# A change to a kernel

A Trainium2 kernel in Tile. Each change is traced through the code before it is run; then its result is given, and at the end why.

## The inputs

From the reference program:

~~~python
D_MODEL = 1024
BATCH = 1
SEQ = 256
DEPTH = 1
DEC_BATCH = 8
DEC_SEQ = 4
PAST_LEN = 2048
PAGE_SIZE = 128
D_CONV = D_MODEL // 2
CONV_WIDTH = 31
D_SSM = D_MODEL // 2
SSM_GROUP = 16
SSM_GROUPS = D_SSM // SSM_GROUP
SSM_STATE = 64
N_EXPERTS = 32
TOP_K = 4
D_FF = D_MODEL
SWIGLU_LIMIT = 7.0
SWIGLU_ALPHA = 1.702
DT_MIN = 1e-3
DT_MAX = 1e-1
LN_EPS = 1e-5
DN_ALPHA = (2 * DEPTH) ** 0.25
DN_BETA = (8 * DEPTH) ** -0.25
IN_COLS = 2 * D_CONV + D_SSM + 2 * D_MODEL
kernel_name = "gated_conv_s5_moe_decoder_step"
_first_inputs = setup_inputs
_narrow_inputs = setup_inputs
~~~

The reference program's inputs, by name, type and shape:

~~~text
x_prompt: float32 [1, 256, 1024]
x_sample: float32 [8, 4, 1024]
state_conv: float32 [1, 8, 30, 512]
state_ssm_re: float32 [1, 8, 32, 64]
state_ssm_im: float32 [1, 8, 32, 64]
c_prompt: float32 [1, 1024]
c_sample: float32 [8, 1024]
w_ada: float32 [1, 1024, 6144]
b_ada: float32 [1, 6144]
w_in: float32 [1, 1024, 3584]
b_in: float32 [1, 3584]
w_dw: float32 [1, 31, 512]
b_dw: float32 [1, 512]
conv_ln_g: float32 [1, 512]
conv_ln_b: float32 [1, 512]
w_pw: float32 [1, 512, 1024]
b_pw: float32 [1, 1024]
lam_re: float32 [1, 32, 64]
lam_im: float32 [1, 32, 64]
log_dt: float32 [1, 32]
b_re: float32 [1, 32, 64, 16]
b_im: float32 [1, 32, 64, 16]
c_re: float32 [1, 32, 16, 64]
c_im: float32 [1, 32, 16, 64]
d_skip: float32 [1, 32, 16]
w_sv: float32 [1, 512, 1024]
b_sv: float32 [1, 1024]
w_sg: float32 [1, 512, 1024]
b_sg: float32 [1, 1024]
w_out: float32 [1, 1024, 1024]
b_out: float32 [1, 1024]
ln1_g: float32 [1, 1024]
ln1_b: float32 [1, 1024]
w_router: float32 [1, 1024, 32]
b_router: float32 [1, 32]
w1: float32 [1, 32, 1024, 2048]
b1: float32 [1, 32, 2048]
w2: float32 [1, 32, 1024, 1024]
b2: float32 [1, 32, 1024]
ln2_g: float32 [1, 1024]
ln2_b: float32 [1, 1024]
~~~

## The kernel

This version passes the check below. Parts that the changes do not touch are left out, as marked.

~~~python
import concourse.bass as bass
from concourse import mybir
F32 = mybir.dt.float32
I32 = mybir.dt.int32
U32 = mybir.dt.uint32
BF16 = mybir.dt.bfloat16
F32R = mybir.dt.float32r
AF = mybir.ActivationFunctionType
ALU = mybir.AluOpType
PSUM = bass.MemoryType.PSUM
P = 128
LEAD, KEEP = 2, 4
ON = {"B00": "V", "B01": "V", "B20": "V", "B21": "V", "B31": "V", "C10": "V", "C11": "V", "C20": "V", "C21": "V", "C30":
      "V", "C31": "V", "C40": "V", "C41": "V", "H2": "G", "L11": "V", "M0": "G", "M1": "G", "M2": "G", "R00": "V", "R01": "G",
      "R11": "G", "R21": "G", "R31": "G", "T00": "V", "T01": "A", "T02": "V", "T03": "A", "T10": "V", "T11": "A", "T20": "V",
      "T21": "A", "T30": "V", "T32": "V", "U01": "A", "U02": "V", "U03": "V", "U11": "A", "U12": "V", "U22": "V", "U23": "V",
      "U30": "G", "U32": "V", "W0": "V", "W2": "V", "W4": "V", "a0": "G", "a2": "G", "b01": "V", "b02": "V", "b03": "V", "b11":
      "V", "b20": "V", "b21": "V", "b22": "V", "b23": "V", "b30": "G", "b32": "G", "b33": "V", "g2": "G", "l2": "G", "l5": "G",
      "l6": "G", "m5": "V", "m7": "V", "n31": "G", "n33": "G", "n51": "G", "o0": "V", "o2": "V", "o3": "V", "o6": "V", "o7": "V",
      "p2": "G", "p6": "G", "pw4": "V", "q10": "G", "q11": "G", "q12": "G", "q15": "G", "q2": "G", "q5": "G", "q9": "G", "s1":
      "G", "sg2": "G", "sv0": "G", "x0": "V", "x1": "V", "x2": "V", "x3": "V", "y00": "A", "y10": "A", "y12": "A", "y21": "V",
      "y22": "A", "y31": "V", "z0": "V", "z1": "V", "z2": "V", "z3": "V", "z4": "V", "z6": "V"}
ORDER = """C3 w0 C2 C0 W0 C1 s0 s1 w1 W1 s2 w2 W2 s3 U0 g0 U1 U3 U2 w3 m t C4 a0 D3 W3 S0 r m D1 S1 S2 L0 D1 R0 L1 R1 m m g1 R2 a1 T m
# ... lines 24 to 27 left out
MED = {"hh0": 0, "mg0": 0, "hh1": 1, "mg1": 1, "cb": 2, "mgh0": 2, "cs": 3, "mgh1": 3, "bb": 4, "H0": 4, "ge": 4, "sq": 4,
       "vh": 4, "xsq0": 4, "H1": 5, "yh": 5, "xa0": 5, "zs": 6, "rs": 6, "xa1": 6, "U": 7, "sv2": 7,
       "xsq1": 7, "b1m": 2, "v": 8, "hm0": 8, "scr": 7, "r4": 9, "yx": 9, "hm1": 9}
SBUF = 212 * 1024 - 4352
MAGIC = 12582912.0
TWO_PI = 6.283185
ALPHA = 2.0 ** 0.25
EPS = 1e-5
ENG = mybir.EngineType
NE = 32
NB = 9
TAIL = 0
class Mem:
    def __init__(self, nc, size):
        nc.alloc_sbuf_tensor("sbuf", (P, size // 4), F32, side="right")
        self.nc, self.base, self.size, self.n = nc, nc.sbuf_top, size, 0
    def at(self, off, shape, dt, name):
        self.n += 1
        return self.nc.alloc_sbuf_tensor_at(f"{name}.{self.n}", list(shape), dt, offset=self.base + off)[:]
class Region:
    def __init__(self, mem, lo, hi):
        self.mem, self.lo, self.hi, self.tags = mem, lo, hi, {}
    def take(self, size):
        o = self.lo
        self.lo += -(-size // 32) * 32
        assert self.lo <= self.hi, (self.lo, self.hi)
        return o
    def reserve(self, tag, size, bufs=1):
        if tag not in self.tags:
            self.tags[tag] = [self.take(size) for _ in range(bufs)]
        return self.tags[tag]
    def tile(self, shape, dt, name, tag=None, bufs=1):
        size = 2 if dt == BF16 else 4
        for n in shape[1:]:
            size *= n
        o = self.reserve(tag or name, size, bufs)
        o.append(o.pop(0))
        return self.mem.at(o[-1], shape, dt, name)
class Slots:
    def __init__(self, mem, offs, words):
        self.mem, self.ready, self.words, self.held = mem, list(offs), words, {}
    def get(self, name, at=0):
        assert self.ready and name not in self.held, (name, list(self.held))
        self.held[name] = self.ready.pop(self.ready.index(at) if at else 0)
        return self.view(name, name)
    def view(self, name, new, lo=0, n=None):
        return self.mem.at(self.held[name] + 4 * lo, (P, n or self.words), F32, new)
    def free(self, *names):
        self.ready += [self.held.pop(n) for n in names]
def front(tc, A, O, cst, wr, mo, ms, fp, pm, hp, hl, h2, comb, posm, cnt, modd, rsc, b1h):
# ... lines 78 to 80 left out
    def psum(name, bufs=4, tag="mm"):
        return pm.tile([P, 512], F32, tag=tag, bufs=bufs, name=name)
    def tr(name):
        return psum(name, 3, "tr")
    def small(shape, name, dt=F32, r=fp):
        return r.tile(shape, dt, name)
    o = fp.take(2240)
    early, late = (Region(fp.mem, o, o + 2240) for _ in range(2))
    def med(name, shape=(4, 288), low=None):
        n = 1
        for d in shape:
            n *= d
        t = (ms.view(name, low) if low else ms.get(name, mo[MED[name]]))[:, 0:n]
        if len(shape) == 2:
            return t.rearrange("p (a b) -> p a b", a=shape[0])
        return t.rearrange("p (a b c) -> p a b c", a=shape[0], b=shape[1])
    def part(name, new, i, n):
        return ms.view(name, f"{new}{i}", 288 * n * i, 288 * n).rearrange("p (a b) -> p a b", a=n)
    def h512(name):
        return fp.tile([P, 512], F32, tag="sg", bufs=2, name=name)
    def split(x, hi, lo, e=nc.vector):
        nc.scalar.copy(hi.bitcast(F32R), x)
        e.tensor_tensor(lo.bitcast(F32R), x, hi, op=ALU.subtract)
    def on(key, least="V"):
        return {"V": V, "G": g, "A": nc.scalar}[ON.get(key, least)]
    def cp(key, out, in_, least="A"):
        e = on(key, least)
        (e.copy if e is nc.scalar else e.tensor_copy)(out, in_)
    def wsplit(name, x, half, k, e):
        hi = fp.tile([P, 1024], F32, tag="hi", bufs=3, name=f"{name}h{half}")
        lo = wr.view(name, f"{name}l{half}", 1024 * half, 1024)
        split(x[:, 1024 * half:1024 * half + 1024], hi, lo, e)
        return [y.rearrange("p (k n) -> p k n", k=k) for y in (hi, lo)]
    def mm3(out, w, x, ks=None, late=False):
        n = len(w)
        for k in ks or range(n):
            (wh, wl), (xh, xl) = ([a.bitcast(F32R) for a in p] for p in (w[k], x[k]))
            nc.tensor.matmul(out, wh, xh, start=k == 0, stop=False)
            nc.tensor.matmul(out, wh, xl, start=False, stop=False)
            if not late:
                nc.tensor.matmul(out, wl, xh, start=False, stop=k == n - 1)
        for k in range(n) if late else ():
            nc.tensor.matmul(out, w[k][1].bitcast(F32R), x[k][0].bitcast(F32R), start=False, stop=k == n - 1)
    def tp(out, in_):
        n = in_.shape[0]
        nc.tensor.transpose(out, in_, ident[0:n, 0:n])
    q = nc.scalar
    g = nc.gpsimd
    V = nc.vector
# ... lines 130 to 133 left out
    def load_ada0(k):
        wada.append(slot(f"wada0_{k}"))
        nc.sync.dma_start(wada[k], A["w_ada"][0, k * P:(k + 1) * P, 0:2048])
# ... lines 137 to 149 left out
    for nm, w in (("b_ada", 48), ("b_in", 28), ("b_dw", 4), ("conv_ln_g", 4), ("conv_ln_b", 4), ("b_pw", 8),
                  ("b_sv", 8), ("b_sg", 8), ("b_out", 8), ("ln1_g", 8), ("ln1_b", 8)):
# ... lines 152 to 157 left out
    def vcol(n, j):
        return vt[:, off[n] + j:off[n] + j + 1]
    def vcols(n, k=8):
        return vt[:, off[n]:off[n] + k]
# ... lines 162 to 168 left out
    def mod_k(ps, k, w):
        for c in range(4):
            nc.tensor.matmul(ps[32 * c:32 * c + 32, :], cT[:, k, :], w[:, c * 512:c * 512 + 512],
                             start=k == 0, stop=k == 7, tile_position=(0, 32 * c))
    def mod_end(gi, m):
        pt = tr(f"tm{gi}")
        for i in range(4):
            tp(pt[:, i * P:i * P + P], m[:, i * P:i * P + P])
        o = small([P, 16, 9], f"md{gi}")
        tt(o.rearrange("p (c i) s -> p c i s", c=4), pt.rearrange("p (i c s) -> p c i s", i=4, c=4)[:, :, :, 0:9],
           vt[:, 16 * gi:16 * gi + 16].rearrange("p (c i) -> p c i", c=4).unsqueeze(3).to_broadcast([P, 4, 4, 9]), op=ALU.add)
        return o
# ... lines 181 to 197 left out
    def frac(x, tmp):
        V.tensor_scalar(tmp, x, MAGIC, None, op0=ALU.add)
        V.tensor_scalar(tmp, tmp, MAGIC, None, op0=ALU.subtract)
        tt(x, x, tmp, op=ALU.subtract)
# ... lines 202 to 235 left out
    def bc16(x):
        return x.unsqueeze(2).to_broadcast([P, 16, 16])
# ... lines 238 to 243 left out
    Q = [slot("Qre").rearrange("p (a s c) -> p a s c", a=16, s=4),
# ... lines 245 to 255 left out
    G = ((slice(0, 64), slice(0, 16)), (slice(64, 128), slice(16, 32)))
# ... lines 257 to 278 left out
    H = [med(f"H{i}", (16, 73)) for i in range(2)]
# ... lines 280 to 282 left out
    W = [slot(f"W{i}").rearrange("p (a q) -> p a q", a=16) for i in range(2)]
    def w_tr(n, ps):
        i, j = n // 4, n % 4
        for a in range(4):
            tp(ps[:, a * P:a * P + P], Q[i][:, 4 * j + a].rearrange("p s c -> p (s c)"))
        return n, ps
    def w_out(n, ps):
        i, j = n // 4, n % 4
        cp(f"W{n}", W[i][:, 4 * j:4 * j + 4], ps.rearrange("p (a q) -> p a q", a=4))
# ... lines 292 to 314 left out
        for nm in ORDER:
# ... lines 316 to 331 left out
    for nm in ORDER:
# ... lines 333 to 344 left out
    loaded, kept = {}, [0]
    def pump(n=None, b=None):
        while loads and (len(wr.ready) > KEEP or n and (n, b) not in loaded):
            m, i = loads.pop(0)
            t = loaded[m, i] = slot(f"{m}{i}")
            nc.sync.dma_start(t, A[m][i] if m != "w_ada" else A[m][0, i % 8 * P:(i % 8 + 1) * P, i // 8 * 2048:(i // 8 + 1) * 2048])
        return loaded.get((n, b))
    ws, todo, half = {}, iter(halves), {}
    def ahead(n=1):
        for _ in range(n):
            x = next(todo, None)
            if x:
                nm, n_, b, h, k = x
                ws[nm] = wsplit(f"{n_}{b}", pump(n_, b), h, k, on(nm, "G" if nm[0] in "po" else "V")) + [f"{n_}{b}"]
    def used(j):
        n = ws.pop(j)[2]
        half[n] = half.get(n, 0) + 1
        if half[n] == 2:
            wr.free(n)
# ... lines 364 to 393 left out
    steps = mod_steps()
    def proj(nm, x=hx, ps=None, ks=None):
        ps = ps or psum(f"z{nm}")
        h, l, _ = ws[nm]
        mm3(ps[:, 0:288], [(h[:, k], l[:, k]) for k in range(8)], x, ks, nm == "s0")
        if not ks or 7 in ks:
            used(nm)
        return ps[:, 0:288]
# ... lines 402 to 410 left out
    U = med("U", (16, 72))
    X = {}
    def st_s(j):
        ps = proj(f"s{j}")
        nc.scalar.activation(zs[:, j], ps, AF.Identity, bias=vcol("b_in", 8 + j))
        ahead()
    def st_w(n):
        X[f"w{n}"] = [w_tr(i, tr(f"tW{i}")) for i in (2 * n, 2 * n + 1)]
    def st_W(n):
        for x in X[f"w{n}"]:
            w_out(*x)
        if n == 3:
            wr.free("Qre", "Qim")
    def st_C(k):
        make_cl(k)
        if k == 4:
            wr.free("pb")
            ms.free("s4a", "s4b")
    def st_U(r):
        for s in range(4):
            o = U.rearrange("p (j r) n -> p r j n", r=4)[32 * s:32 * s + 32, r]
            i_ = zs.rearrange("p j (n s) -> p s j n", s=4)[32 * r:32 * r + 32, s]
            cp(f"U{r}{s}", o, i_, "G" if s % 2 else "A")
    def st_g(j):
        pg = proj(f"g{j}")
        X["sg"] = h512(f"sgl{j}")[:, 0:288]
        nc.scalar.activation(X["sg"], pg, AF.Sigmoid, bias=vcol("b_in", 4 + j))
        ahead()
    def st_a(j):
        pa, sg = proj(f"a{j}"), X["sg"]
        V.scalar_tensor_tensor(cb[:, j, 30:286], pa[:, 0:256], vcol("b_in", j), sg[:, 0:256], op0=ALU.add, op1=ALU.mult)
        V.scalar_tensor_tensor(cs[:, j, :, 30:34], pa[:, 256:288].rearrange("p (s i) -> p s i", i=4), vcol("b_in", j),
                               sg[:, 256:288].rearrange("p (s i) -> p s i", i=4), op0=ALU.add, op1=ALU.mult)
        ahead()
    def st_e(_):
        g.dma_start(O["conv_s"], cs[:, :, :, 4:34])
        g.dma_start(O["conv_p"], cb[:, :, 256:286])
    v = []
    def vt_(j):
        if not v:
            v.append(med("v"))
        return v[0][:, j, 0:256] if isinstance(j, int) else v[0][:, j, 0:256]
    def conv2(j):
        V.tensor_scalar(vt_(j), cb[:, j, 0:256], wd[:, 0, j:j + 1], vcol("b_dw", j), op0=ALU.mult, op1=ALU.add)
        yield
        for k in range(1, 31):
            V.scalar_tensor_tensor(vt_(j), cb[:, j, k:k + 256], wd[:, k, j:j + 1], vt_(j), op0=ALU.mult, op1=ALU.add)
            yield
    def conv1(j, n):
        for k in range(31):
            t = fp.tile([P, n, 256], F32, tag="tap", bufs=2, name=f"tap{k}") if k else vt_(slice(j, j + n))
            for i in range(n):
                nc.scalar.activation(t[:, i], cb[:, j + i, k:k + 256], AF.Identity, scale=wd[:, k, j + i:j + i + 1],
                                     bias=0.0 if k else vcol("b_dw", j + i))
            if k:
                g.tensor_tensor(vt_(slice(j, j + n)), vt_(slice(j, j + n)), t, op=ALU.add)
            yield
    taps = {"D": (x for j in range(2) for x in conv2(j)), "A": conv1(2, 2)}
    def st_D(n):
        for _ in range(n):
            next(taps["D"], None)
    def st_A(n):
        for _ in range(n):
            next(taps["A"], None)
    vs = small([P, 4, 8, 4], "vs")
    def st_x(i):
        w = X[f"x{i}"] = slot(f"win{i}")
        t = w[:, 0:992].rearrange("p (s i k) -> p s i k", s=8, i=4)
        c = cs[:, i]
        c = bass.AP(tensor=c.tensor, offset=c.offset, ap=[c.ap[0], [34, 8], [1, 4], [1, 31]])
        w = wd[:, :, i].unsqueeze(1).unsqueeze(1).to_broadcast([P, 8, 4, 31])
        on(f"x{i}", "G").tensor_tensor(t, c, w, op=ALU.mult)
    def st_X(i):
        t = X[f"x{i}"][:, 0:992].rearrange("p (s i k) -> p s i k", s=8, i=4)
        V.tensor_reduce(vs[:, i], t, axis=mybir.AxisListType.X, op=ALU.add)
        wr.free(f"win{i}")
    gts = {}
    def gt(j):
        j = (j + 8) % 16
        if j // 6 not in gts:
            gts[j // 6] = slot(f"gt{j // 6}")
        return gts[j // 6][:, (j % 6) * 288:(j % 6) * 288 + 288]
    def st_q(j):
        ps = proj(f"q{j}")
        nc.scalar.activation(gt(j), ps, AF.Sigmoid, bias=vcol("b_in", 12 + j))
        ahead()
        X["gates"] = X.get("gates", 0) + 1
        if X["gates"] == 16:
            ms.free("hh0", "hh1")
    def st_m(_):
        next(steps)
    ssm = small([P, 2, 16, 8], "ssm")
    def st_S(n):
# ... lines 504 to 509 left out
        S = []
# ... lines 511 to 524 left out
    def scan(i):
        wro = X["wro"]
        V.tensor_tensor_scan(wro[:, i * 1024:i * 1024 + 1024], X["r4"], wro[:, i * 1024:i * 1024 + 1024], 0.0, op0=ALU.mult, op1=ALU.add)
    after = (slice(1, 64), slice(0, 63)), (slice(72, 73), slice(63, 64))
    def st_r(_):
        X["r4"] = med("r4", (16, 64)).rearrange("p a n -> p (a n)")
        r4v = X["r4"].rearrange("p (a n) -> p a n", a=16)
        nc.scalar.copy(r4v, mag[:, 3].unsqueeze(2).to_broadcast([P, 16, 64]))
        g.memset(r4v[:, :, 0:1], 0.0)
# ... lines 534 to 570 left out
    def st_L(i):
        clt.append(slot(f"CL{i}").rearrange("p (a k c) -> p a k c", k=4, a=16))
        g.memset(clt[i], 0.0)
        for n, (rr, cc) in enumerate(G):
            cp(f"L{i}{n}", clt[i][rr, :, :, cc], cld[i][rr])
        if i:
            wr.free("CLd")
    def st_t(_):
        X["T"] = slot("T").rearrange("p (a q) -> p a q", a=16)
        g.memset(X["T"], 0.0)
        X["dg"] = h512("dg")[0:32].rearrange("p (a c) -> p a c", a=16)
        tt(X["dg"], ident[0:32, 0:32].unsqueeze(1).to_broadcast([32, 16, 32]), dsk.unsqueeze(2).to_broadcast([32, 16, 32]), op=ALU.mult)
# ... lines 583 to 635 left out
    def proj4(nm, j, x):
        h, l, _ = ws[f"{nm}{j - j % 2}"]
        c = slice(j % 2 * P, j % 2 * P + P)
        ps = psum(f"{nm}{j}")
        mm3(ps[:, 0:288], [(h[:, k, c], l[:, k, c]) for k in range(4)], x)
        if j % 2:
            used(f"{nm}{j - 1}")
            ahead()
        return ps[:, 0:288]
    def mg(j):
        return X["mg"][j][:, 0]
# ... lines 647 to 650 left out
    def st_M(_):
        g1c, a2, b2 = md[1][:, 0:8], md[2][:, 0:8], md[1][:, 8:16]
        X.update(g1c=g1c, a2=a2, b2=b2)
        g.tensor_tensor(gb, g1c, vcols("b_out").unsqueeze(2).to_broadcast(b9), op=ALU.mult)
        g.tensor_scalar(a2, a2, 1.0, None, op0=ALU.add)
        g.tensor_tensor(t9, a2, vcols("ln1_b").unsqueeze(2).to_broadcast(b9), op=ALU.mult)
        g.tensor_tensor(b2, b2, t9, op=ALU.add)
        g.tensor_tensor(a2, a2, vcols("ln1_g").unsqueeze(2).to_broadcast(b9), op=ALU.mult)
        g.tensor_scalar(lga[:, 0:8], vcols("ln1_g"), ALPHA, None, op0=ALU.mult)
        g.tensor_scalar(lga[:, 8:16], vcols("ln1_b"), ALPHA, None, op0=ALU.mult)
    def b84(x, h):
        return x[:, 4 * h:4 * h + 4, 1:9].unsqueeze(3).to_broadcast([P, 4, 8, 4])
    def smp(x):
        return x[:, :, 256:288].rearrange("p j (s i) -> p j s i", i=4)
# ... lines 665 to 679 left out
    def st_E(_):
        st_D(100)
        st_A(100)
        fp.tags["hi"].insert(0, min(fp.tags["tap"]))
        ms.free("cb", "cs")
        X["on512"] = small([P, P], "on512", r=late2)
        g.memset(X["on512"], 1.0 / 512.0)
        g.tensor_tensor(v[0][:, :, 256:288].rearrange("p j (s i) -> p j s i", i=4), vs,
                        vcols("b_dw", 4).unsqueeze(2).unsqueeze(3).to_broadcast([P, 4, 8, 4]), op=ALU.add)
# ... lines 689 to 702 left out
    M = (P, P, 32)
    lgt = small([P, 3, 32], "lgt", r=late)
    lgb = small([P, 3, 32], "lgb", r=late)
    def st_i(_):
        wrt = X["wrt"] = small([P, 8, 32], "wrt", r=late2)
        q.dma_start(wrt, A["w_router"][0].rearrange("(k p) e -> p k e", p=P))
        X["brt"] = small([P, 32], "brt", r=late)
        q.dma_start(X["brt"], A["b_router"].to_broadcast([P, 32]))
        X["tri"] = small([P, P], "tri", r=late2)
        q.dma_start(X["tri"], A["params"][:, 480:608])
    def st_I(_):
        g.memset(lgt, 0.0)
        X["wrp"] = small([P, 8, 32], "wrp", r=late2)
        a2, b2 = X["a2"], X["b2"]
        X["h2b"] = fp.tile([P, 2, 1024], F32, "h2b", "tab")
        X["bb"] = [b2[:, :, 0:1].to_broadcast([P, 8, P]), small([P, 8, 32], "b2s", r=late2)]
        g.tensor_copy(X["bb"][1].rearrange("p k (s i) -> p k s i", i=4), b2[:, :, 1:9].unsqueeze(3).to_broadcast([P, 8, 8, 4]))
        g.tensor_tensor(X["wrp"], X["wrt"], a2[:, :, 0:1].to_broadcast([P, 8, 32]), op=ALU.mult)
    def st_h(i):
        m = M[i + 1]
        for h in range(2):
            ps = psum(f"h2b{i}_{h}")
            for k in range(4):
                nc.tensor.matmul(ps[0:m, k * P:k * P + P], X["bb"][i][:, 4 * h + k], ident, start=True, stop=True)
            nc.scalar.copy(X["h2b"][0:m, i, 512 * h:512 * h + 512], ps[0:m])
        ps = psum(f"lgb{i}")
        for k in range(8):
            nc.tensor.matmul(ps[0:m, 0:32], X["bb"][i][:, k], X["wrt"][:, k], start=k == 0, stop=k == 7)
        for t in (2,) if i else (0, 1):
            tt(lgb[0:m, t], ps[0:m, 0:32], X["brt"][0:m], op=ALU.add)
# ... lines 733 to 770 left out
    def st_k(_):
        ps = tr("g2")
        tp(ps[0:72, 0:P], md[2][:, 8:16].rearrange("p c s -> p (c s)"))
        g2 = h512("g2")[0:72, 0:P]
        nc.scalar.copy(g2, ps[0:72, 0:P])
        nc.sync.dma_start(modd.rearrange("s (c p) -> c s p", c=8), g2)
    def st_p(j):
        if j == 0:
# ... lines 779 to 781 left out
            for h in range(2):
                nc.sync.dma_start(xa[h], A["xT"][:, 4 * h:4 * h + 4])
                g.tensor_scalar(smp(xa[h]), smp(xa[h]), ALPHA, None, op0=ALU.mult)
                g.tensor_tensor(smp(xa[h]), smp(xa[h]), b84(gb, h), op=ALU.add)
        if j > 1:
# ... lines 787 to 798 left out
    for nm in ORDER:
        do[nm[0]](int(nm[1:] or 0))
        pump()
    xa, wrt, wrp, brt, tri, h2b, g1c, a2, mgh, mgl = (X[n] for n in (
# ... lines 803 to 807 left out
    def mean_mm(j):
        nc.tensor.matmul(pmu[:, 0:288], on1k, xa[j // 4][:, j % 4], start=j == 0, stop=j == 7)
    first = [psum(f"zo{j}") for j in range(3)]
    for ks in (range(0, 4), range(4, 6), range(6, 8)):
        for j in range(3):
            proj(f"o{j}", mp, first[j], ks)
    for j in range(8):
        ps = first[j][:, 0:288] if j < 3 else proj(f"o{j}", mp)
        ahead()
        xj = xa[j // 4][:, j % 4]
        V.scalar_tensor_tensor(xj[:, 0:256], ps[:, 0:256], g1c[:, j, 0:1], xj[:, 0:256], op0=ALU.mult, op1=ALU.add)
        ts = late.tile([P, 8, 4], F32, tag="ts", bufs=2, name=f"ts{j}")
# ... lines 820 to 832 left out
    def quads(ps, w, x, h, cols):
        for i in range(4):
            nc.tensor.matmul(ps[32 * i:32 * i + 32, cols], w[i], x[h][:, i, cols], start=h == 0, stop=h == 1, tile_position=(0, 32 * i))
# ... lines 836 to 860 left out
    for j in range(8):
# ... lines 862 to 864 left out
        else:
            g.tensor_scalar(y, z, a2[:, j, 0:1], None, op0=ALU.mult)
    def to_rows(t, h):
        ps, m = psum(f"th{t}_{h}"), M[t]
        for i in range(4):
            tp(ps[0:m, i * P:i * P + P], hm[h][:, i, t * P:t * P + m])
        c = slice(512 * h, 512 * h + 512)
        V.scalar_tensor_tensor(h2[0:m, t, c], ps[0:m], rsc[0:m, t:t + 1], h2b[0:m, t // 2, c], op0=ALU.mult, op1=ALU.add)
# ... lines 873 to 884 left out
    for rr in (slice(32, 64), slice(64, 128)):
        V.memset(msk[rr, 2], 0.0)
    ps = tr("pos")[:, 0:96].rearrange("p (t e) -> p t e", t=3)
    to_rows(0, 0)
    to_rows(1, 0)
# ... lines 890 to 894 left out
    V.scalar_tensor_tensor(posm, ps, 1.0, msk, op0=ALU.add, op1=ALU.mult)
    V.tensor_scalar(posm, posm, -1.0, None, op0=ALU.add)
    for t, h in ((1, 1), (2, 0), (2, 1)):
        to_rows(t, h)
# ... lines 899 to 911 left out
def moe(tc, sb, wring, pm, ident, iotaj, h2, comb, posm, cnt, b1s3, sel, place, acc, accs, w1, w2, tail, pre, ln_rows, first, final):
    nc = tc.nc
    engs = [ENG.PE, ENG.DVE, ENG.Activation]
    def at_(o, shape, name):
        return sb.mem.at(o, shape, F32, name)
    def bank(tag, name):
        return pm.tile([P, 512], F32, tag=tag, bufs=1, name=name)
    o_ac, o_s, o_g1, o_sg, o_ht, o_yp, o_y1, o_g, o_gst, o_ac2, o_htx, o_atx = (
        place[n] for n in ("acts", "S", "g1", "sg", "ht", "ysp", "y1", "G", "gst", "acts2", "htx", "atx"))
    acts = [at_(o + 1024 * j, [P, 256], f"acts{2 * i + j}") for i, o in enumerate((o_ac, o_ac2, o_ac2 + 2048)) for j in range(2)]
    ats = [at_(o + 1024 * j, [P, 256], f"at{2 * i + j}") for i, o in enumerate((o_sg, o_atx)) for j in range(2)]
    hts = [at_(o, [P, 4, P], f"ht{i}") for i, o in enumerate((o_ht, o_htx))]
    ysp = at_(o_yp, [P, 1024], "ysp")
    ysx = at_(o_y1, [P, 1024], "ysx")
    wt = {}
    b1v = b1s3.rearrange("p (u c n) -> p u c n", u=2, c=4)
    todo = [(e, i) for e in range(NE) for i in range(12)]
    at = (NE - 1) * 12 + TAIL
    todo[at:at] = [(NE, i) for i in range(len(tail))]
    def load(n):
        for e, i in todo[:n]:
            t = wring.get(f"w_{e}_{i}").rearrange("p (h d) -> p h d", h=2)
            if e == NE:
                tail[i](t)
            elif i < 8:
                nc.sync.dma_start(t.rearrange("p h d -> p (h d)"), w1[e, i * P:(i + 1) * P, :])
            else:
                nc.sync.dma_start(t, w2[e, (i - 8) * 2 * P:(i - 7) * 2 * P, :].rearrange("(h p) d -> p h d", p=P))
            wt.setdefault(e, []).append(t)
        del todo[:n]
    def done(e, ks):
        wring.free(*(f"w_{e}_{k}" for k in ks))
        load(len(ks))
    def onehot(e, p):
        s = at_(o_sg + 1024 * (p == 2) if p else o_s, [P, 3, 64], f"S_{e}_{p}")
        nc.vector.tensor_tensor(s, iotaj[:, p * 64:p * 64 + 64].unsqueeze(1).to_broadcast([P, 3, 64]),
                                posm[:, :, e:e + 1].to_broadcast([P, 3, 64]), op=ALU.is_equal)
        return s
    def gather_mm(e, p, s):
        nm = f"_{e}_{p}"
        g = pm.tile([P, 512], F32, tag="m", bufs=2, name=f"ga{nm}")
        for t in range(3):
            for c in range(2):
                nc.tensor.matmul(g[64 * c:64 * c + 64, :], s[:, t, :], h2[:, t, c * 512:c * 512 + 512],
                                 start=t == 0, stop=t == 2, tile_position=(0, 64 * c))
        gs = at_(o_g1, [P, 512], f"gs{nm}")
        nc.scalar.copy(gs, g)
        return gs
    def gather_tr(e, p, gs):
        ht = hts[p > 0]
        tp = pm.tile([P, 4, P], F32, tag="m", bufs=2, name=f"gt_{e}_{p}")
        for h in range(4):
            nc.tensor.transpose(tp[:, h], gs[:, h * P:h * P + P], ident)
        nc.scalar.copy(ht, tp)
        return ht
    def silu(nm, a, g, m=0):
        g1 = at_(o_g1 + 1024 * m, [P, 256], f"g1{nm}")
        nc.vector.tensor_scalar_min(g1, g[:, 0:256], 7.0)
        sg = at_(o_sg + 1024 * m, [P, 256], f"sg{nm}")
        nc.scalar.activation(sg, g1, AF.Sigmoid, scale=1.702)
        nc.vector.tensor_scalar(a, g[:, 256:512], -7.0, 7.0, op0=ALU.max, op1=ALU.min)
        nc.vector.scalar_tensor_tensor(a, a, 1.0, g1, op0=ALU.add, op1=ALU.mult)
        nc.vector.tensor_tensor(a, a, sg, op=ALU.mult)
    def ff1_mm(e, ht, r, w, outs):
        for c, (o, tp) in enumerate(outs):
            nc.tensor.matmul(o, sel[0:96, e:e + 1].to_broadcast([96, w]), b1v[0:96, :, c, :], start=True, stop=False, tile_position=tp)
        for k in range(8):
            wk = wt[e][k].rearrange("p u (c n) -> p c u n", c=4)
            for c, (o, tp) in enumerate(outs):
                nc.tensor.matmul(o, ht[:, k % 4, 64 * (k // 4) + r:64 * (k // 4) + r + w], wk[:, c], start=False, stop=k == 7,
                                 tile_position=tp)
    def ff1(e, b):
        gu = bank("ABC"[b and 1 + b % 2], f"gu_{e}_{b}")
        outs = [(gu[32 * c:32 * c + 32, :].rearrange("p (u n) -> p u n", u=2), (0, 32 * c)) for c in range(4)]
        ff1_mm(e, hts[b > 1], 32 * (b % 2), 32, outs)
        silu(f"_{e}_{b}", acts[b], gu, b % 2)
    def act_tr(nm, bs, tag="D"):
        tp = bank(tag, f"at{nm}")
        for m, (a, t) in enumerate(bs):
            for h in range(2):
                o = 256 * m + 128 * h
                nc.tensor.transpose(tp[:, o:o + P], a[:, h * P:h * P + P], ident)
        for m, (a, t) in enumerate(bs):
            nc.scalar.copy(t, tp[:, 256 * m:256 * m + 256])
    def ff2(e, b, ys, r, fill={}):
        y = bank("CBA"[b and 1 + b % 2], f"y_{e}_{b}")
        at = ats[b if b < 2 else 2 + b % 2]
        for kt in range(8):
            if kt in fill:
                fill[kt]()
            c, h = kt // 2, kt % 2
            for q in range(4):
                nc.tensor.matmul(y[32 * q:32 * q + 32, 0:256], at[:, h * P + 32 * c:h * P + 32 * c + 32],
                                 wt[e][8 + c][:, h, 256 * q:256 * q + 256], start=kt == 0, stop=kt == 7, tile_position=(0, 32 * q))
        for q in range(4):
            i, s = slice(32 * q, 32 * q + 32), slice(256 * q, 256 * q + 256)
            if e + 1 == NE and b < 2:
                nc.vector.tensor_tensor(wt[NE][0][r:r + 32, 0, s], y[i, 0:256], wt[NE][1][i, 0, s], op=ALU.mult)
            (nc.vector.tensor_copy if q % 2 and b else nc.scalar.copy)(ys[r:r + 32, s], y[i, 0:256])
    def gates_a(o, e, p, n):
        nm = f"_{e}_{p}_{n}"
        ne, np = (n, 1) if p == 0 else (1, n)
        g = at_(o, [P, 3, n, 64], f"G{nm}")
        bc = [P, 3, n, 64]
        io = iotaj[:, p * 64:p * 64 + 64 * np].rearrange("p (n s) -> p n s", n=np).unsqueeze(1).to_broadcast(bc)
        def per(x):
            return x[:, :, e:e + ne].unsqueeze(3).to_broadcast(bc)
        nc.vector.tensor_tensor(g, io, per(posm), op=ALU.is_equal)
        nc.vector.tensor_tensor(g, g, per(comb), op=ALU.mult)
        return g
    def gates_b(o, nm, g, n):
        W = 64 * n
        gp = pm.tile([P, 512], F32, tag="m", bufs=2, name=f"gp{nm}")
        for t in range(3):
            nc.tensor.transpose(gp[0:W, t * P:t * P + P], g[:, t].rearrange("p e s -> p (e s)"), ident)
        gst = at_(o, [P, 288], f"gst{nm}")
        nc.scalar.copy(gst[0:W], gp[0:W, 0:288])
        return gst
    def scatter(nm, gst, ys, W, gated=False):
        for t in range(2):
            for n in range(2):
                sc = pm.tile([P, 512], F32, tag="sc", bufs=2, name=f"sc{nm}_{t}_{n}")
                nc.tensor.matmul(sc, gst[0:W, t * P:t * P + P], ys[0:W, n * 512:n * 512 + 512], start=True, stop=True)
                a = acc[:, t, n * 512:n * 512 + 512]
                if gated:
                    u = at_(o_htx, [P, 512], f"u{nm}_{t}_{n}")
                    nc.vector.tensor_tensor(u, sc, wt[NE][1][:, 0, n * 512:n * 512 + 512], op=ALU.mult)
                    sc = u
                nc.vector.tensor_tensor(a, a, sc, op=ALU.add)
        ss = pm.tile([P, 512], F32, tag="sc", bufs=2, name=f"ss{nm}")
        for c in range(4):
            nc.tensor.matmul(ss[32 * c:32 * c + 32, 0:256], gst[0:W, 256:288], ys[0:W, c * 256:c * 256 + 256],
                             start=True, stop=True, tile_position=(0, 32 * c))
        ss = ss[:, 0:256]
        if gated:
            u = at_(o_atx, [P, 256], f"us{nm}")
            nc.vector.tensor_tensor(u, ss, wt[NE][1][:, 1, 256:512], op=ALU.mult)
            ss = u
        nc.vector.tensor_tensor(accs, accs, ss, op=ALU.add)
    def more(e, reg, p):
        nm = f"_{e}_{p}"
        ht = gather_tr(e, p, gather_mm(e, p, onehot(e, p)))
        gu = [bank("BC"[m], f"gu{nm}_{m}") for m in range(2)]
        ff1_mm(e, ht, 0, 64, [(gu[c // 2][64 * (c % 2):64 * (c % 2) + 64, :].rearrange("p (u n) -> p u n", u=2), (0, 64 * (c % 2)))
                              for c in range(4)])
        for m in range(2):
            silu(f"{nm}_{m}", ats[2 + m], gu[m], m)
        act_tr(nm, list(zip(ats[2:], ats[:2])))
        gst = gates_b(o_atx, nm, gates_a(o_g1, e, p, 1), 1)
        y = bank("B", f"y{nm}")
        for kt in range(8):
            c, h = kt // 2, kt % 2
            for q in range(2):
                nc.tensor.matmul(y[64 * q:64 * q + 64, :], ats[c // 2][:, h * P + 64 * (c % 2):h * P + 64 * (c % 2) + 64],
                                 wt[e][8 + c][:, h, 512 * q:512 * q + 512], start=kt == 0, stop=kt == 7, tile_position=(0, 64 * q))
        for q in range(2):
            nc.scalar.copy(ysx[0:64, 512 * q:512 * q + 512], y[64 * q:64 * q + 64, :])
        scatter(nm, gst, ysx, 64, e + 1 == NE)
        if 64 * p + 64 < 32 * NB:
            with tc.If(reg > 64 * p + 64):
                more(e, reg, p + 1)
    def hint(e, reg, half, b):
        tc.mark_branch_hint_location(f"{half}{e}_{b}", hint=reg > 32 * b, engines=engs)
    def tokens(e):
        reg = nc.values_load(cnt[32:33, e:e + 1], engines=engs, min_val=0, max_val=288)
        hint(e, reg, "a", 1)
        return reg
    def rest(e, reg, half, f, b=1):
        with tc.If(reg > 32 * b, label=f"{half}{e}_{b}"):
            if b < 5:
                hint(e, reg, half, b + 1)
            end = f(b)
            if b < 5:
                rest(e, reg, half, f, b + 1)
            if end:
                end()
    def ph1(e, reg):
        def f(b):
            if b % 2 == 0:
                gather_tr(e, b // 2, gather_mm(e, b // 2, onehot(e, b // 2)))
            ff1(e, b)
            if b == 5:
                with tc.If(reg > 192):
                    more(e, reg, 3)
        rest(e, reg, "a", f)
        hint(e, reg, "b", 1)
        ff1(e, 0)
    def ph2(e, reg, tr):
        last = e + 1 == NE
        def f(b):
            end, fill = None, {}
            if b == 2:
                nm = f"_{e}_x"
                gst = gates_b(o_g, nm, gates_a(o_g, e, 1, 2), 2)
                def end():
                    scatter(nm, gst, ysx, P, e + 2 >= NE)
            if b < 5:
                fill[4] = lambda: act_tr(f"_{e}_{b + 1}", [(acts[b + 1], ats[2 + (b + 1) % 2])])
            ff2(e, b, *((ysp, 64 * (e % 2) + 32) if b == 1 else (ysx, 32 * b - 64)), fill)
            return end
        rest(e, reg, "b", f)
        reg = None if last else tokens(e + 1)
        if last:
            p1 = first("")
        ff2(e, 0, ysp, 64 * (e % 2), {0: tr})
        if last:
            final("", p1, pair[0], wt[NE][0][:, 0], ysp, wt[NE][1])
        return reg
    pair = []
    steps = pre()
    load(len(wring.ready))
    def step(n=1):
        for _ in range(n):
            if "xa" in wring.held and next(steps, 0) == 0:
                load(1)
    with tc.manual_schedule(engines={ENG.PE, ENG.DVE, ENG.Activation, ENG.Pool}):
        gather_tr(0, 0, gather_mm(0, 0, onehot(0, 0)))
        for t in (acc, accs, ysp[0:64], ysx, *acts[1:]):
            nc.gpsimd.memset(t, 0.0)
        reg = tokens(0)
        for e in range(NE):
            last = e + 1 == NE
            if not last:
                s = onehot(e + 1, 0)
            if e % 2 == 1:
                ga = gates_a(o_g, e - 1, 0, 2)
            ph1(e, reg)
            done(e, range(8))
            if e:
                step()
            if not last:
                gs = gather_mm(e + 1, 0, s)
            if e % 2 == 0 and e > 0:
                scatter(f"_{e}", gst, ysp, P)
            if e % 2 == 1:
                gst = gates_b(o_gst, f"_{e}", ga, 2)
            if e == NE - 2:
                x, g = wt[NE]
                for t in range(2):
                    nc.gpsimd.tensor_tensor(acc[:, t], acc[:, t], g[:, 0], op=ALU.mult)
                    nc.gpsimd.tensor_tensor(acc[:, t], acc[:, t], x[:, t], op=ALU.add)
                nc.gpsimd.tensor_tensor(accs, accs, g[:, 1, 256:512], op=ALU.mult)
                nc.gpsimd.tensor_tensor(accs, accs, g[:, 1, 0:256], op=ALU.add)
            if last:
                nc.gpsimd.tensor_tensor(wt[NE][0][0:64, 0], ysp[0:64], wt[NE][1][0:64, 0], op=ALU.mult)
                pair.append(gst)
                ln_rows()
            act_tr(f"_{e}", list(zip(acts[:2], ats[:2])))
            if last:
                nc.scalar.activation(at_(o_s, [P, 1], "sqrt"), ident[:, 0:1], AF.Sqrt)
            reg = ph2(e, reg, lambda: None if last else gather_tr(e + 1, 0, gs))
            done(e, range(8, 12))
            if e == 0:
                step(3)
                nc.gpsimd.memset(ysp[64:128], 0.0)
def kernel_body(tc, A, O, ring):
    nc = tc.nc
    mem = Mem(nc, SBUF)
    cp = Region(mem, 0, 33 * 1024 + 512)
    with tc.tile_pool(name="dram", bufs=1, space=bass.MemoryType.DRAM) as dr:
        cc = cp.tile([P, 480], F32, name="consts")
        nc.scalar.dma_start(cc, A["params"][:, 0:480])
        ones = cp.tile([P, 4], F32, name="ones")
        nc.vector.memset(ones, 1.0)
        eps = cp.tile([P, 1], F32, name="eps")
        nc.vector.memset(eps, EPS)
        cst = {"ident": cc[:, 0:128], "iota": cc[:, 128:448], "pm32": cc[:, 448:480], "ones": ones, "eps": eps, "lga": cp.tile([P, 16], F32, name="lga")}
        o = cp.take(12288)
# ... lines 1180 to 1182 left out
        comb = cp.tile([P, 3, 32], F32, name="comb")
        posm = cp.tile([P, 3, 32], F32, name="posm")
        cnt = cp.tile([P, 32], I32, name="cnt")
        sel = cp.tile([P, 32], BF16, name="sel")
        nc.vector.tensor_copy(sel, cc[:, 448:480])
        rsc = cp.tile([P, 3], F32, name="rsc")
        b1h = cp.tile([P, 2048], BF16, name="b1h")
        modd = dr.tile([9, 1024], F32, name="modd")
        x1d = dr.tile([256, 1024], F32, name="x1d")
        xsd = dr.tile([P, 256], F32, name="xsd")
# ... lines 1193 to 1202 left out
        with tc.tile_pool(name="fps", bufs=1, space=PSUM) as pm:
            with tc.manual_schedule(engines={ENG.PE, ENG.DVE, ENG.Activation, ENG.Pool}):
                xa, lga = front(tc, A, O, cst, wr, mo, ms, fp, pm, hp, hl, h2, comb, posm, cnt, modd, rsc, b1h)
        with tc.tile_pool(name="mps", bufs=1, space=PSUM) as pm:
            place = {}
            def put(end, **sizes):
                for n, size in sizes.items():
                    place[n] = sb.take(size)
                assert sb.lo <= end, (sb.lo, end)
                sb.lo = end
            wr.ready += [sb.take(8192) for _ in range((m6[4] - sb.lo) // 8192)]
            put(m6[4], acts=2048, accs=1024, G=1536)
            wr.ready.append(sb.take(8192))
            wr.get("xa", m6[4])
            put(m6[5] + 4672, gst=1152)
            put(SBUF, acts2=4096, htx=2048, atx=2048, acc=8192, ysp=4096, S=768, y1=4096, g1=2048, ht=2048, sg=2048, dm=64)
            acc = mem.at(place["acc"], [P, 2, 1024], F32, "acc")
            accs = mem.at(place["accs"], [P, 256], F32, "accs")
            b2s = mem.at(place["ysp"], [96, 1024], F32, "b2")[64:96]
            nc.gpsimd.dma_start(b2s, A["b2"][0])
            ident = cst["ident"]
            def pre():
                ps = pm.tile([P, 512], F32, tag="m", bufs=2, name="cbt")
                for t in range(3):
                    nc.tensor.transpose(ps[0:32, t * P:t * P + P], comb[:, t, :], ident)
                cbt = mem.at(place["sg"], [96, 288], F32, "cbts")[64:96]
                nc.scalar.copy(cbt, ps[0:32, 0:288])
                for t in range(2):
                    for n in range(2):
                        ps = pm.tile([P, 512], F32, tag="sc", bufs=2, name=f"b2_{t}_{n}")
                        nc.tensor.matmul(ps, cbt[:, t * P:t * P + P], b2s[:, n * 512:n * 512 + 512], start=True, stop=True)
                        a = acc[:, t, n * 512:n * 512 + 512]
                        nc.vector.tensor_tensor(a, a, ps, op=ALU.add)
                ps = pm.tile([P, 512], F32, tag="sc", bufs=2, name="b2_s")
                for c in range(4):
                    nc.tensor.matmul(ps[32 * c:32 * c + 32, 0:256], cbt[:, 256:288], b2s[:, c * 256:c * 256 + 256],
                                     start=True, stop=True, tile_position=(64, 32 * c))
                nc.vector.tensor_tensor(accs, accs, ps[:, 0:256], op=ALU.add)
                yield
                ps = pm.tile([P, 512], F32, tag="sc", bufs=2, name="rsb")
                dg = mem.at(place["G"], [P, 3, P], F32, "dg")
                for t in range(3):
                    m = P if t < 2 else 32
                    nc.vector.tensor_scalar(dg[0:m, t, 0:m], ident[0:m, 0:m], rsc[0:m, t:t + 1], None, op0=ALU.mult)
                    nc.tensor.matmul(ps[:, t * P:t * P + m], ones[0:m, 0:1].to_broadcast([m, P]), dg[0:m, t, 0:m], start=True, stop=True)
                for j in range(8):
                    x = xa[j // 4][:, j % 4]
                    nc.vector.tensor_tensor(x, x, ps[:, 0:288], op=ALU.mult)
                    nc.gpsimd.tensor_scalar(x, x, lga[:, j:j + 1], lga[:, 8 + j:9 + j], op0=ALU.mult, op1=ALU.add)
                yield
                ys = mem.at(place["htx"], [P, 1024], F32, "x1s")
                for t in range(2):
                    for h in range(2):
                        ps = pm.tile([P, 512], F32, tag="m", bufs=2, name=f"tx{t}_{h}")
                        for i in range(4):
                            nc.tensor.transpose(ps[:, i * P:i * P + P], xa[h][:, i, t * P:t * P + P], ident)
                        nc.scalar.copy(ys[:, 512 * h:512 * h + 512], ps)
                    nc.scalar.dma_start(x1d[t * P:t * P + P], ys)
                    if t:
                        break
                    ps = pm.tile([P, 512], F32, tag="m", bufs=2, name="txs")
                    xs = mem.at(place["G"], [P, 256], F32, "x1ss")
                    for j in range(8):
                        c, i = j // 2, j % 2
                        nc.tensor.matmul(ps[32 * c:32 * c + 32, i * P:i * P + P], xa[j // 4][:, j % 4, 256:288], ident,
                                         start=True, stop=True, tile_position=(0, 32 * c))
                    nc.scalar.copy(xs, ps[:, 0:256])
                    nc.scalar.dma_start(xsd, xs)
                    yield
                wr.free("xa")
            def tail_x(t):
                nc.sync.dma_start(t, x1d.rearrange("(t p) d -> p t d", t=2))
            def tail_g(t):
                nc.sync.dma_start(t[:, 0], modd[0:1, 0:1024].to_broadcast([P, 1024]))
                nc.sync.dma_start(t[:, 1, 0:256], xsd)
                for c in range(4):
                    n = slice(256 * c, 256 * c + 256)
                    nc.sync.dma_start(t[32 * c:32 * c + 32, 1, 256:512], modd[1:9, n].unsqueeze(1).to_broadcast([8, 4, 256]))
                    for i, w in enumerate(("ln2_g", "ln2_b")):
                        nc.sync.dma_start(t[32 * c:32 * c + 32, 1, 512 + 256 * i:768 + 256 * i], A[w][:, n].to_broadcast([32, 256]))
            lnt = mem.at(h2off, [P, 2, 1024], F32, "lnt")
            yp = O["y_prompt"].rearrange("b (t p) d -> p (b t) d", p=P)
            H = [slice(0, 512), slice(512, 1024)]
            def ln_rows():
                for i, n in enumerate(("ln2_g", "ln2_b")):
                    nc.sync.dma_start(lnt[:, i], A[n].to_broadcast([P, 1024]))
            def psum(name, tag):
                return pm.tile([P, 512], F32, tag=tag, bufs=1 + (len(tag) > 1), name=name)
            def first(nm):
                p1 = [psum(f"s1{h}{nm}", "AB"[h]) for h in range(2)]
                for h in range(2):
                    nc.tensor.matmul(p1[h], ident, acc[:, 1, H[h]], start=True, stop=False)
                return p1
            def final(nm, p1, gst, ysg, ys, g):
                V = nc.vector
# ... lines 1298 to 1301 left out
                u = mem.at(place["g1"], [P, 256], F32, "ul")
                def share(t, h, ps, first=True):
                    nc.tensor.matmul(ps, gst[:, t * P:t * P + P], ysg[:, H[h]], start=first, stop=True)
                def rstd(mv, var):
                    nc.scalar.activation(mv[:, 2:3], var, AF.Sqrt, bias=eps)
                    return lambda: V.reciprocal(mv[:, 2:3], mv[:, 2:3])
                def norm(out, s, mv, gg, bb):
                    V.scalar_tensor_tensor(out, s, mv[:, 0:1], gg, op0=ALU.subtract, op1=ALU.mult)
                    V.scalar_tensor_tensor(out, out, mv[:, 2:3], bb, op0=ALU.mult, op1=ALU.add)
                def norm_p(out, s, mv, gg, bb, first=True):
                    if first:
                        V.tensor_scalar(mv[:, 3:4], mv[:, 0:1], mv[:, 2:3], -1.0, op0=ALU.mult, op1=ALU.mult)
                    nc.scalar.activation(out, s, AF.Identity, bias=mv[:, 3:4], scale=mv[:, 2:3])
                    nc.gpsimd.tensor_tensor(out, out, gg, op=ALU.mult)
                    nc.gpsimd.tensor_tensor(out, out, bb, op=ALU.add)
                p0 = [psum(f"s0{h}{nm}", "sc") for h in range(2)]
                for h in range(2):
                    share(0, h, p0[h])
                ss = psum(f"ss{nm}", "D")
                for c in range(4):
                    nc.tensor.matmul(ss[32 * c:32 * c + 32, 0:256], gst[:, 256:288], ys[:, c * 256:c * 256 + 256],
                                     start=True, stop=True, tile_position=(0, 32 * c))
                for h in range(2):
                    share(1, h, p1[h], False)
                V.tensor_scalar(m4, cst["pm32"].unsqueeze(1).to_broadcast([P, 4, 32]), 0.25, None, op0=ALU.mult)
                m4 = m4.rearrange("p c n -> p (c n)")
                for h in range(2):
# ... lines 1329 to 1331 left out
                r0 = rstd(mvs[0], mvs[0][:, 1:2])
                V.tensor_tensor(u, ss[:, 0:256], g[:, 1, 256:512], op=ALU.mult)
                r0()
                for h in range(2):
# ... lines 1336 to 1340 left out
                nc.tensor.matmul(mm[:, 0:1], m4, sq[:, 8:9], start=True, stop=True)
                V.bn_stats(sts[1][:, 0], p1[0])
                mv = mvs[2]
                V.tensor_copy(mv[:, 0:1], mm[:, 0:1])
                V.bn_stats(sts[1][:, 1], p1[1])
                V.tensor_tensor(sq[:, 10:11], sq[:, 8:9], mv[:, 0:1], op=ALU.subtract)
                V.bn_aggr(mvs[1][:, 0:2], sts[1])
# ... lines 1348 to 1352 left out
                r2 = rstd(mv, mm[:, 0:1])
                norm(acc[:, 1, H[0]], p1[0], mvs[1], lnt[:, 0, H[0]], lnt[:, 1, H[0]])
                r2()
                norm(acc[:, 1, H[1]], p1[1], mvs[1], lnt[:, 0, H[1]], lnt[:, 1, H[1]])
                norm(accs, accs, mv, g[:, 1, 512:768], g[:, 1, 768:1024])
                for t, h in ((0, 0), (1, 0), (1, 1), (0, 1)):
                    nc.scalar.dma_start(yp[:, t, H[h]], acc[:, t, H[h]])
                nc.scalar.dma_start(O["y_sample"], accs)
            moe(tc, sb, wr, pm, ident, cst["iota"], h2, comb, posm, cnt, b1h, sel, place, acc, accs,
                A["w1"][0], A["w2"][0], [tail_x, tail_g], pre, ln_rows, first, final)
_RAW = ['x_prompt', 'x_sample', 'w_ada', 'w_router', 'b_router',
        'w1', 'b1', 'w2', 'b2', 'ln2_g', 'ln2_b']
_OUT = [('y_prompt', (1, 256, 1024)), ('y_sample', (128, 256)), ('states', (128, 2, 16, 9)),
        ('conv_s', (128, 4, 8, 30)), ('conv_p', (128, 4, 30))]
_RING = 12
def _layout(I):
    import numpy as np
    f = np.float32
    def cols(v):
        return v.reshape(-1, 128).T
    def gp(v):
        return v.reshape(16, 128).T
# ... lines 1375 to 1378 left out
    parts = [np.eye(128), np.broadcast_to(np.arange(320), (128, 320)), np.tile(np.eye(32), (4, 1)),
             np.triu(np.ones((128, 128)), 1),
             c.T.reshape(8, 128, 9).transpose(1, 0, 2).reshape(128, 72),
             gp(I['lam_re'][0]), gp(I['lam_im'][0]), gp(np.repeat(I['log_dt'][0], 64)), np.tile(I['d_skip'][0].reshape(16, 32).T, (4, 1))]
# ... lines 1383 to 1390 left out
    L = {n: I[n] for n in _RAW}
# ... lines 1392 to 1399 left out
def _unlayout(R):
    import numpy as np
    st = R['states'].reshape(2, 64, 2, 16, 9).transpose(2, 4, 3, 0, 1).reshape(2, 9, 32, 64)
    cs = R['conv_s'].transpose(2, 3, 1, 0).reshape(1, 8, 30, 512)
    cp = R['conv_p'].transpose(2, 1, 0).reshape(1, 1, 30, 512)
    c = np.ascontiguousarray
    return (R['y_prompt'], c(R['y_sample'].reshape(4, 8, 4, 256).transpose(1, 2, 0, 3)).reshape(8, 4, 1024), c(cp), c(st[0:1, 0:1]), c(st[1:2, 0:1]), c(cs), c(st[0:1, 1:]), c(st[1:2, 1:]))
def kernel(**inputs):
# ... lines 1408 to 1413 left out
    for name, a in _layout({n: np.asarray(v) for n, v in inputs.items()}).items():
        arrays[f"in_{name}_dram"] = a
        A[name] = nc.dram_tensor(f"in_{name}_dram", a.shape, mybir.dt.from_np(a.dtype), kind="ExternalInput").ap()
    for name, shape in _OUT:
        O[name] = nc.dram_tensor(f"out_{name}_dram", shape, F32, kind="ExternalOutput").ap()
# ... lines 1419 to 1423 left out
~~~

## The check

Each version is built for the chip and then run in the instruction-level simulator with its race detector on. The run must end, and the outputs must be finite and agree with the reference within bounds. A version can fail by a data race, a semaphore race, a deadlock, NaN or inf, wrong values, a read of memory that it has not written, or a refusal by the build. The simulator fills memory that was never written with NaN and refuses most reads of bytes that still belong to an earlier tile. Tile gives a tile its slot at its first write; tiles of one tag take their slots in the order in which the code first writes them, while other ready work may be reordered; a deadlock over slots is found when the kernel is built.

## Change 1, to the kernel above

~~~diff
--- before.py
+++ after.py
@@ -943,7 +943,7 @@
         wring.free(*(f"w_{e}_{k}" for k in ks))
         load(len(ks))
     def onehot(e, p):
-        s = at_(o_sg + 1024 * (p == 2) if p else o_s, [P, 3, 64], f"S_{e}_{p}")
+        s = at_(o_sg if p else o_s, [P, 3, 64], f"S_{e}_{p}")
         nc.vector.tensor_tensor(s, iotaj[:, p * 64:p * 64 + 64].unsqueeze(1).to_broadcast([P, 3, 64]),
                                 posm[:, :, e:e + 1].to_broadcast([P, 3, 64]), op=ALU.is_equal)
         return s
@@ -972,18 +972,20 @@
         nc.vector.tensor_scalar(a, g[:, 256:512], -7.0, 7.0, op0=ALU.max, op1=ALU.min)
         nc.vector.scalar_tensor_tensor(a, a, 1.0, g1, op0=ALU.add, op1=ALU.mult)
         nc.vector.tensor_tensor(a, a, sg, op=ALU.mult)
-    def ff1_mm(e, ht, r, w, outs):
+    def ff1_mm(e, ht, r, w, outs, fill={}):
         for c, (o, tp) in enumerate(outs):
             nc.tensor.matmul(o, sel[0:96, e:e + 1].to_broadcast([96, w]), b1v[0:96, :, c, :], start=True, stop=False, tile_position=tp)
         for k in range(8):
+            if k in fill:
+                fill[k]()
             wk = wt[e][k].rearrange("p u (c n) -> p c u n", c=4)
             for c, (o, tp) in enumerate(outs):
                 nc.tensor.matmul(o, ht[:, k % 4, 64 * (k // 4) + r:64 * (k // 4) + r + w], wk[:, c], start=False, stop=k == 7,
                                  tile_position=tp)
-    def ff1(e, b):
+    def ff1(e, b, fill={}):
         gu = bank("ABC"[b and 1 + b % 2], f"gu_{e}_{b}")
         outs = [(gu[32 * c:32 * c + 32, :].rearrange("p (u n) -> p u n", u=2), (0, 32 * c)) for c in range(4)]
-        ff1_mm(e, hts[b > 1], 32 * (b % 2), 32, outs)
+        ff1_mm(e, hts[b > 1], 32 * (b % 2), 32, outs, fill)
         silu(f"_{e}_{b}", acts[b], gu, b % 2)
     def act_tr(nm, bs, tag="D"):
         tp = bank(tag, f"at{nm}")
@@ -1086,38 +1088,37 @@
             if end:
                 end()
     def ph1(e, reg):
+        ss = {}
         def f(b):
-            if b % 2 == 0:
-                gather_tr(e, b // 2, gather_mm(e, b // 2, onehot(e, b // 2)))
+            if b in (1, 3):
+                ss[b // 2 + 1] = onehot(e, b // 2 + 1)
+            else:
+                if b < 5:
+                    gather_tr(e, b // 2, gather_mm(e, b // 2, ss.pop(b // 2)))
             ff1(e, b)
             if b == 5:
                 with tc.If(reg > 192):
                     more(e, reg, 3)
         rest(e, reg, "a", f)
         hint(e, reg, "b", 1)
-        ff1(e, 0)
-    def ph2(e, reg, tr):
-        last = e + 1 == NE
+        ff1(e, 0, {5: lambda: act_tr(f"_{e}_1", [(acts[1], ats[1])])})
+    def ph2(e, reg):
+        gs = []
         def f(b):
             end, fill = None, {}
+            if b == 1:
+                gs.append(gates_a(o_g, e, 1, 2))
             if b == 2:
-                nm = f"_{e}_x"
-                gst = gates_b(o_g, nm, gates_a(o_g, e, 1, 2), 2)
+                nm, gst = f"_{e}_x", []
+                fill[2] = lambda: gst.append(gates_b(o_g, nm, gs.pop(), 2))
                 def end():
-                    scatter(nm, gst, ysx, P, e + 2 >= NE)
+                    scatter(nm, gst[0], ysx, P, e + 1 >= NE)
             if b < 5:
                 fill[4] = lambda: act_tr(f"_{e}_{b + 1}", [(acts[b + 1], ats[2 + (b + 1) % 2])])
             ff2(e, b, *((ysp, 64 * (e % 2) + 32) if b == 1 else (ysx, 32 * b - 64)), fill)
             return end
         rest(e, reg, "b", f)
-        reg = None if last else tokens(e + 1)
-        if last:
-            p1 = first("")
-        ff2(e, 0, ysp, 64 * (e % 2), {0: tr})
-        if last:
-            final("", p1, pair[0], wt[NE][0][:, 0], ysp, wt[NE][1])
-        return reg
-    pair = []
+        return None if e + 1 == NE else tokens(e + 1)
     steps = pre()
     load(len(wring.ready))
     def step(n=1):
@@ -1133,17 +1134,18 @@
             last = e + 1 == NE
             if not last:
                 s = onehot(e + 1, 0)
-            if e % 2 == 1:
-                ga = gates_a(o_g, e - 1, 0, 2)
             ph1(e, reg)
             done(e, range(8))
+            if e % 2 == 0 and e:
+                scatter(f"_{e}", gst, ysp, P)
+            reg = ph2(e, reg)
+            if e % 2 == 0:
+                ga = gates_a(o_g, e, 0, 2)
             if e:
                 step()
             if not last:
                 gs = gather_mm(e + 1, 0, s)
-            if e % 2 == 0 and e > 0:
-                scatter(f"_{e}", gst, ysp, P)
-            if e % 2 == 1:
+            if e % 2 == 0:
                 gst = gates_b(o_gst, f"_{e}", ga, 2)
             if e == NE - 2:
                 x, g = wt[NE]
@@ -1154,13 +1156,17 @@
                 nc.gpsimd.tensor_tensor(accs, accs, g[:, 1, 0:256], op=ALU.add)
             if last:
                 nc.gpsimd.tensor_tensor(wt[NE][0][0:64, 0], ysp[0:64], wt[NE][1][0:64, 0], op=ALU.mult)
-                pair.append(gst)
                 ln_rows()
-            act_tr(f"_{e}", list(zip(acts[:2], ats[:2])))
+            act_tr(f"_{e}", [(acts[0], ats[0])])
             if last:
                 nc.scalar.activation(at_(o_s, [P, 1], "sqrt"), ident[:, 0:1], AF.Sqrt)
-            reg = ph2(e, reg, lambda: None if last else gather_tr(e + 1, 0, gs))
+                p1 = first("")
+            else:
+                gather_tr(e + 1, 0, gs)
+            ff2(e, 0, ysp, 64 * (e % 2))
             done(e, range(8, 12))
+            if last:
+                final("", p1, gst, wt[NE][0][:, 0], ysp, wt[NE][1])
             if e == 0:
                 step(3)
                 nc.gpsimd.memset(ysp[64:128], 0.0)
~~~

### Trace

1. The hunks, in order.
- `onehot`: for p = 2 the tile S moves from `o_sg + 1024` to `o_sg`.
- `ff1_mm` and `ff1` gain a `fill` hook inside the k loop.
- `ph1`: `onehot` for p = 1, 2 moves to b = 1, 3; the gather stays at b = 2, 4; `act_tr` of `acts[1]` into `ats[1]` (bank D) is issued at k = 5 of `ff1(e, 0)`.
- `ph2`: `gates_a(o_g, e, 1, 2)` moves to b = 1, `gates_b` to kt = 2 of b = 2; the gated flag changes from `e + 2 >= NE` to `e + 1 >= NE`; `ff2(e, 0)`, `first` and `final` leave the function.
- Main loop: `scatter` and `ph2` come straight after `done(e, range(8))`; pair gates are built at even e for (e, e + 1); `step()` follows `ph2`; `act_tr` of `acts[0]` alone; `gather_tr(e + 1, 0)` and `ff2(e, 0)` come last.

2. Layout from `put(SBUF, ... g1=2048, ht=2048, sg=2048, dm=64)`. `o_sg` holds `ats[0]` in bytes 0 to 1023 and `ats[1]` in bytes 1024 to 2047. `silu` with m = b % 2 writes `sg` at `o_sg + 1024 * m` and `g1` at `o_g1 + 1024 * m`. S is 3 × 64 × 4 = 768 bytes.

3. Does S survive from its new write to its read? At b = 1, `S_e_1` is written at `o_sg` bytes 0 to 767. `ff1(e, 1)` has m = 1 and writes `sg` at bytes 1024 to 2047, clear of it. At b = 2, `gather_mm` reads S before `silu` with m = 0 writes byte 0 onward. At b = 3, `S_e_2` goes to `o_sg` again, `silu` has m = 1, and b = 4 reads it first. The move off `o_sg + 1024` is what keeps `sg` of b = 3 from overwriting it. Block b = 2 nests inside block b = 1, so every read has its write. At b = 5, `b < 5` is false and no `pop` happens. S is intact.

4. Does `ats[1]` survive? It is written at k = 5 of `ff1(e, 0)`, after all of `rest(e, reg, "a", f)`, so the m = 1 `sg` writes and `more` precede it. `silu` of b = 0 writes only bytes 0 to 1023. `ff2(e, 1)` reads `ats[1]` inside `ph2`, and no write to `o_sg + 1024` lies between. `acts[1:]` is zeroed by the opening memsets, so the unconditional transpose at e = 0 reads written bytes. The transposes go to bank D while the group accumulates in bank A; the Trainium skill, "PSUM — Partial Sum Buffer", states that the clearing of written-bits covers only the bank holding the output. Group A is unharmed.

5. `ats[0]` and the later steps. `act_tr(f"_{e}", [(acts[0], ats[0])])` comes after `step()`, whose first segment at e = 0 or later writes `cbts` at `place["sg"]`, 1152 bytes on partitions 64 to 95. That covers `ats[0]` and 128 bytes of `ats[1]`. `step()` now follows `ph2`, so `ats[1]` has been read; `ats[0]` is written afterwards. At e = 0 `step(3)` follows `ff2(0, 0)`. No live data lies under `cbts`.

6. The `o_g` region, 1536 bytes. At b = 1 `G_e_1_2` ([P, 3, 2, 64], 1536 bytes) is written; `gates_b` at b = 2 transposes it into PSUM and then writes `gst` (1152 bytes) over it; `end()` reads that `gst`. If reg lies in 33 to 64, G is written and never read.

7. Does `ga` survive until `gates_b`? The new order at even e is:
`ga = gates_a(o_g, e, 0, 2)`, `if e: step()`, `gather_mm`, `gst = gates_b(o_gst, f"_{e}", ga, 2)`.
`pre()` writes the same bytes: `dg = mem.at(place["G"], [P, 3, P], ...)` in segment 2 and `xs = mem.at(place["G"], [P, 256], ...)` in segment 3. The question is which segment runs at which e.

8. Counting `next(steps, 0)`. `yield` returns None, so `== 0` holds only at exhaustion. At the end of e = 0, `step(3)` runs segment 1 (b2), segment 2 (`dg`) and segment 3 (t = 0, `xs`, third `yield`). At e = 0 `gates_b` consumed `ga` before `ff2(0, 0)` and `step(3)`. At e = 1, `step()` runs t = 1: it writes `ys` at `place["htx"]`, breaks and runs `wr.free("xa")`. At e = 2, `"xa" in wring.held` is false and `step()` emits nothing. So no write to `place["G"]` falls between `ga` and `gates_b`. The suspicion closes on that count.

9. `ys` at `place["htx"]` is 4096 bytes and covers `htx` and `atx` (`hts[1]`, `ats[2]`, `ats[3]`). `xs` at `place["G"]` is read by a DMA, then overwritten by `G_1_1_2`; Tile draws the dependency for these traced accesses to overlapping bytes, which the fixed-address tiles rely on throughout.

10. `ysp` and the pair scatter. Expert 0 writes rows 32 to 63 (if reg > 32) and 0 to 31; expert 1 writes rows 96 to 127 and 64 to 95. The memset of `ysp[64:128]` ends e = 0, after segment 1 read `b2s`. At e = 2, `scatter` reads `ysp` with `gst` of pair (0, 1), built at e = 0 from experts 0 and 1, before `ph2(2)` writes row 32 and before `gates_b` rewrites `o_gst`. At e = 30 the scatter covers (28, 29), and `gst` becomes (30, 31) for `final`. Rows and experts match.

11. Gating. At e = 30, `ph2` now precedes the multiplication of `acc` by g, so its extra scatter must be ungated: 31 >= 32 is false. At e = 31 it follows, and 32 >= 32 is true. `more` keeps `e + 1 == NE`. `first("")` now reads `acc[:, 1]` after the scatter of e = 31, as needed.

12. The last expert and `wt[NE][0]`. `ff2(31, 1)` now writes `wt[NE][0][96:128, 0]` in `ph2`; x was last read at e = 30. The GpSimd product writes rows 0 to 63, `ff2(31, 0)` rows 64 to 95. If reg ≤ 32, rows 96 to 127 hold finite x against zero gates. With TAIL = 0 the two tail loads precede expert 31's loads, and the load count before `x, g = wt[NE]` at e = 30 is unchanged, since `done(e, range(8))` still precedes it.

13. Banks. `ff2` uses "CBA": b = 0 C, b = 1 A, b = 2 B. At e = 31, `p1` takes A and B after `ph2`, while y takes C, and `final` takes `sc` and D after `act_tr` has evacuated D. In b = 2, `gates_b` uses tag `m` during the group in bank B. Tag `m` with two slots: `gather_mm`, `gates_b`, `gather_tr` each release on their own copy. No slot cycle forms.

14. `gs` at `o_g1` is written by `gather_mm(e + 1, 0)` and read by `gather_tr` with no `silu` between. `hts[0]` is rewritten after `ph1(e)` has read it. `tokens(e + 1)` still follows `rest(..., "b")`. Part of `final` is left out, and its arguments are unchanged.

15. Weighing. No fault follows from the printed lines. The riskiest new access is the read of `ga` at `o_g` across `step()`; it is closed by `step(3)` at e = 0 and `wr.free("xa")` at e = 1. Next is `ats[1]`, closed by m = 0 in `silu` of b = 0. A residual risk lies in ordering across the `If` blocks. The forecast is a pass.

Verdict before the run: it passes the check (chance of passing: 77 in 100).

### Result

The version read memory that it had not written, or went out of bounds.

~~~text
RuntimeError: Attempt to read data for sbuf tensor xa1.300_2326 (id: 306) accessed memory that's potentially conflicting with
  - gst_0.427_3956 (line 46, 
~~~

## Trying a fix

The message says a read of `xa1.300_2326` (id 306) meets bytes of `gst_0.427_3956`; it is cut after line 46. Only `gates_b(o_gst, f"_{e}", ga, 2)` at e = 0 makes `gst_0` on that path. `wr.get("xa", m6[4])` holds 8192 bytes, but both halves of `xa` take 2 × 4608 = 9216, so `gst`, placed next, likely lies on the tail of `xa1`. `pre()` still reads `xa` in `step(3)` and in e = 1's `step()`. The old odd-e build came after that last `step()`; the change's `if e % 2 == 0` puts it before. The first pair's `gst` must follow e = 1's `step()`. `ga` must wait too, since `dg`, `xs` and `G_1_1_2` overwrite `o_g`. Both therefore move to e = 1; later pairs stay.

~~~diff
--- before.py
+++ after.py
@@ -1140,11 +1140,11 @@
                 scatter(f"_{e}", gst, ysp, P)
             reg = ph2(e, reg)
-            if e % 2 == 0:
-                ga = gates_a(o_g, e, 0, 2)
+            if e == 1 or e and e % 2 == 0:
+                ga = gates_a(o_g, e - e % 2, 0, 2)
             if e:
                 step()
             if not last:
                 gs = gather_mm(e + 1, 0, s)
-            if e % 2 == 0:
+            if e == 1 or e and e % 2 == 0:
                 gst = gates_b(o_gst, f"_{e}", ga, 2)
             if e == NE - 2:
~~~

At e = 1 `ga` covers experts 0 and 1 after `ph2(1)`. The last segment of `pre()` writes only `htx`, reads `xa` and frees it; then `gates_b` writes `o_gst`, in time for the scatter at e = 2. At e = 0 nothing touches `o_gst`. The later pairs keep their order. The remaining risk is a second fault in the reordered `If` blocks or in the last expert, which the early stop hid; none shows in the printed lines. Chance of passing: 84 in 100.

The patched version passed the check.

The run confirms that building the first pair's gates at e = 1 closes the fault; the patched version was not run on a chip. It cures the fault and gives up only the early build for pair (0, 1). Moving `gst` would be another place, but free space is not shown. The exact offsets were a guess, since `m6` and the placement of `xa` are in left-out lines; the message alone shows that the bytes overlap. "Writes only `htx`" is false: `ys` is 4096 bytes and also covers `atx`, `nc.scalar.dma_start(x1d[t * P:t * P + P], ys)` writes DRAM, and the transposes write PSUM. "At e = 0 nothing touches `o_gst`" holds only for `gst` tiles: `step(3)` still reads and updates `xa1` on bytes shared with it.

## Why change 1 failed

By the code a chip is harmed too: gates replace residual data, and the in-place update of `x` corrupts the gates (size of error not run).

The trace in hindsight. No step asked what lies under `o_gst`. Step 2 took its layout from the last `put(SBUF, ...)` alone and skipped `put(m6[5] + 4672, gst=1152)`. Step 10 accepted "`gst` of pair (0, 1), built at e = 0" after checking rows, experts and the order against later writes, as if `o_gst` were private. Steps 7 and 8 tested `ga` against the writes of `pre()`, but not the write of `gst` against its reads, although step 8 counted that `pre()` goes on until e = 1.

The offsets `m6` are left out, yet the size of the slot named "xa" could be held against the `xa` data.

Step 5 is loose: `cbts` is written only in `step(3)` at the end of e = 0, never by a `step()` ahead of `act_tr`. The pass in step 15 falls with step 10.

To carry over. When a change moves the first write of a fixed-address tile earlier in the program, work out from the `take` and `put` sizes which earlier tile shares those bytes. Then check that the earlier tile's last use, deferred steps of a generator included, still comes first.
